# A change to a kernel

A Trainium2 kernel in raw Bass. Each change is traced through the code before it is run; then its result is given, and at the end why.

## The inputs

From the reference program:

~~~python
D_MODEL = 1024
BATCH = 1
SEQ = 256
DEPTH = 2
GRID_W = 64
CTX_LEN = 256
ROPE_THETA = 10000.0
NORM_EPS = 1e-6
SUBLN_EPS = 1e-5
LN_EPS = 1e-5
Q_BLOCK = 128
A_GROUPS = 8
A_WIDTH = D_MODEL // 2
A_GROUP_DIM = A_WIDTH // A_GROUPS
A_CHUNK = 128
B_HEADS = 4
B_HEAD_DIM = 64
B_V_DIM = 2 * B_HEAD_DIM
B_WIDTH = B_HEADS * B_V_DIM
B_QK = B_HEADS * 2 * B_HEAD_DIM
EVEN_IN = 3 * A_WIDTH + 2 * B_QK + 2 * B_WIDTH
EVEN_MIX = A_WIDTH + B_WIDTH
EVEN_SPLITS = (A_WIDTH, 2 * A_WIDTH, 3 * A_WIDTH, 3 * A_WIDTH + B_QK,
               3 * A_WIDTH + 2 * B_QK, 3 * A_WIDTH + 2 * B_QK + B_WIDTH)
C_HEADS = 8
C_NOPE = 128
C_ROPE = 64
C_V = 128
C_Q_RANK = 256
C_KV_RANK = 128
C_WIDTH = C_HEADS * C_V
ODD_IN = C_Q_RANK + C_KV_RANK + C_ROPE + C_WIDTH
ODD_SPLITS = (C_Q_RANK, C_Q_RANK + C_KV_RANK, C_Q_RANK + C_KV_RANK + C_ROPE)
N_EVEN = (DEPTH + 1) // 2
N_ODD = DEPTH // 2
F32 = jnp.float32
HEAD_DIM = 64
HEADS_A = 8
HEADS_B = 8
HEADS_C = 8
WIDTH = HEADS_A * HEAD_DIM
def setup_inputs(seed=0):
    out = dict(first_inputs(seed))
    for name, value in second_inputs(seed + 1).items():
        if name != "x":
            out[name + "_2"] = value
    return out
def setup_inputs(seed=0):
    import zlib
    import numpy as np
    out = dict(_drawn_inputs(seed))
    spreads = {}
    factors = {'norm_w': 8.0,
     'ada_b': 5.768,
     'a_bs': 8.0,
     'a_ln_w': 8.0,
     'a_ln_b': 8.0,
     'b_lq1': 8.0,
     'b_lk1': 4.053,
     'b_lq2': 189.136,
     'b_lk2': 8.0,
     'b_subln_w': 8.0,
     'c_q_norm_w': 8.0,
     'c_wq_b': 2.697,
     'c_kv_norm_w': 8.0,
     'final_w': 2.702,
     'norm_gain_2': 4.118,
     'forget_bias_2': 2.866}
    for name, (base, spread) in spreads.items():
        noise = np.random.default_rng([zlib.crc32(name.encode()), seed]).standard_normal(out[name].shape)
        drawn = base * np.exp(spread * noise) if base else spread * noise
        out[name] = __import__('jax').numpy.asarray(drawn.astype(out[name].dtype))
    for name, factor in factors.items():
        out[name] = (out[name] * factor).astype(out[name].dtype)
    return out
~~~

## The kernel

This version passes the check below. Parts that the changes do not touch are left out, as marked.

~~~python
from contextlib import ExitStack
import numpy as np
import concourse.bass as bass
import concourse.mybir as mybir
F32 = mybir.dt.float32
F32R = mybir.dt.float32r
I32 = mybir.dt.int32
ALU = mybir.AluOpType
ACT = mybir.ActivationFunctionType
AX_X = mybir.AxisListType.X
P = 128
D = 1024
KT = D // P
SEQ = 256
TOK = 512
LAT, CTX = slice(0, SEQ), slice(SEQ, TOK)
NORMED, EARLY = (LAT, CTX), (CTX, LAT)
GRID_W = 64
NORM_EPS = 1e-6
# ... lines 20 to 27 left out
QK_SCALE = 0.125
# ... lines 29 to 33 left out
MERGE0 = MISC0 + N_SMALL
IDX_SCALE = float(HEADS) ** -0.5 * float(HEAD_DIM) ** -0.5
TOPK = 64
LAYERS_2 = 2
MASKED = -1e30
# ... lines 39 to 46 stand in the diff
NTRIP = 12
def constants():
    pos = np.arange(SEQ)
    half = B_HEAD_DIM // 2
    inv = np.float32(10000.0) ** (-np.arange(0, half, 2, dtype=np.float32) / np.float32(half))
    row = (pos // GRID_W).astype(np.float32)[:, None] * inv[None, :]
    col = (pos % GRID_W).astype(np.float32)[:, None] * inv[None, :]
# ... lines 54 to 88 left out
    for half in range(2):
# ... lines 90 to 95 left out
    last = {"av": "act", "au": "act", "bv": "act", "bq": "act", "bk": "act", "az": "dve", "bz": "dve", "eout": "dve",
            "ckv": "act", "kr": "act", "cq": "act", "cz": "dve", "oout": "dve",
            "qi": "act", "q": "act", "k": "act", "g": "dve", "out": "dve"}
# ... lines 99 to 117 left out
C0, C1, C2 = len(L0_CHUNKS), len(L1_CHUNKS), len(B2_CHUNKS)
B1_CHUNKS = L0_CHUNKS + L1_CHUNKS
CB = C0 + C1
NADA = 3 * KT
# ... lines 122 to 126 left out
RB = CB
# ... lines 128 to 137 left out
G2_OF = {(k, i): g for g, (k, i, e, c) in enumerate(G2)}
# ... lines 139 to 173 left out
MIX_ORDER = [i for s in sorted(L0_SPLITS) for i in L0_SPLITS[s]]
# ... lines 175 to 181 left out
HALVED = 5
# ... lines 183 to 190 left out
FEW_SLOT, LOG_SLOT, ROWS_SLOT, DECAY_SLOT = 9, 18, 20, 21
NORM_SLOT = {1: (0, 1), 2: (2, 3, 4), 3: (5, 6, 7)}
X_SLOT = {52 + k: k for k in range(KT)}
DECAY_ROWS = (0, 64, 96)
# ... lines 195 to 200 stand in the diff
ROPE_ORDER = [name for _, name in ROPE_ORDER]
def rope_number(pair):
    return ROPE_ORDER.index(("k", pair))
def rope_free(pair):
# ... lines 205 to 240 left out
TB, NT2 = len(TR1), len(TR2)
# ... lines 242 to 248 left out
def weight_source(t, name, i, layer=None):
    def cols(w, c0, n):
        return w.rearrange("(k p) m -> p k m", p=P)[:, :, c0:c0 + n]
# ... lines 252 to 263 left out
    if name == "cz":
        return cols(ow, C_Q_RANK + C_KV_RANK + C_ROPE + P * i, P)
    if name == "wkv":
        return cols(t["c_wkv_b"][0], WEL * i, WEL)
    if name == "wq":
        return cols(t["c_wq_b"][0], 2 * C_QH * i, 2 * C_QH)
    if name == "oout":
        return cols(t["odd_w_out"][0], P * i, P)
# ... lines 272 to 277 stand in the diff
    if name == "qi":
        return cols(w, IDX0 + P * i, P)
    if name == "misc":
        return cols(w, MISC0, N_SMALL)
    if name == "merge":
        b, half, j = i
        return cols(w, MERGE0 + BRANCH_ORDER[b] * D + 512 * half, 512)[:, 2 * j:2 * j + 2, :]
# ... lines 285 to 299 left out
def build_program(nc, t, out):
    with ExitStack() as ctx:
# ... lines 302 to 305 left out
        def sem(name):
            return ctx.enter_context(nc.semaphore(name))
# ... lines 308 to 311 left out
        x_t = sb("x_t", [P, KT, TOK])
        h_hi, h_lo = sb("h_hi", [P, KT, TOK], F32R), sb("h_lo", [P, KT, TOK], F32R)
        raw = sb("raw", [P, NRAW, WEL])
        w_hi, w_lo = sb("w_hi", [P, NSPLIT, WEL], F32R), sb("w_lo", [P, NSPLIT, WEL], F32R)
        work = sb("work", [P, 12288])
        const = sb("const", [P, K_END])
        ones = sb("ones", [P, P])
        vec = sb("vec", [P, V_END])
# ... lines 320 to 322 left out
        scr = sb("scr", [P, 2, TOK])
# ... lines 324 to 334 left out
        col = sb("col", [P, 4, 4])
        gain2_0 = sb("gain2_0", [P, KT])
        small = sb("small", [P, 64])
# ... lines 338 to 340 left out
        ident = const[:, K_ID:K_ID + P]
# ... lines 342 to 390 left out
        qi_h, ki_h = x_t[:, 0:4, CTX], x_t[:, 4, CTX]
        g_hi = m_hi[:, 0:NTRIP * SEQ].rearrange("p (t n) -> p t n", t=NTRIP)
        g_lo = m_lo[:, 0:NTRIP * SEQ].rearrange("p (t n) -> p t n", t=NTRIP)
        fbias = sb("fbias", [P, LAYERS_2, HEADS])
        pick = sb("pick", [P, HEADS], F32R)
        decays = [h_hi[:, 0, EARLY[lay]] for lay in range(LAYERS_2)]
        misc_raw = prob[:, :, :].rearrange("p a (k m) -> p (a k) m", m=P)[:, :, 0:N_SMALL]
# ... lines 398 to 404 stand in the diff
        vec_in, ident_in, const_in, ws_in, ln_in, lam_in, misc_in, stored = (
            sem("vec_in"), sem("ident_in"), sem("const_in"), sem("ws_in"), sem("ln_in"), sem("lam_in"),
            sem("misc_in"), sem("stored"))
        ones_set, eps_set, lam_set = sem("ones_set"), sem("eps_set"), sem("lam_set")
# ... lines 409 to 413 left out
        hi_done, lo_done = sem("hi_done"), sem("lo_done")
        proj_done, half_done = sem("proj_done"), sem("half_done")
        freed = {"act": sem("freed_act"), "dve": sem("freed_dve")}
        tr_done, tr_free = sem("tr_done"), sem("tr_free")
        sq_done, sq_added = sem("sq_done"), sem("sq_added")
        x_squared = sem("x_squared")
        stat_mm, col_set, rs_set = sem("stat_mm"), sem("col_set"), sem("rs_set")
# ... lines 421 to 444 left out
        decay_set = sem("decay_set")
        is_done, is_relu, is_acc = sem("is_done"), sem("is_relu"), sem("is_acc")
        sc2_done, neg_set, exp2_set, prob2_set, pv2_done, o2_set = (
            sem("sc2_done"), sem("neg_set"), sem("exp2_set"), sem("prob2_set"), sem("pv2_done"), sem("o2_set"))
# ... lines 449 to 456 stand in the diff
        def layer_gain(lay, k):
            c = V_GAIN2 + KT * lay + k
            return vec[:, c:c + 1] if lay else gain2_0[:, k:k + 1]
        def square_sums(s, nt):
            return sc[:, 1, 0:nt] if s in (2, 3) else ac[:, 0:nt]
        def token_tile(cols, n):
            return slice(cols.start + P * n, cols.start + P * n + P)
        def merge_turned(lay, half, n):
# ... lines 465 to 472 stand in the diff
            if r >= RB:
                return B2_CHUNKS[(r - RB) % C2][0]
            return B1_CHUNKS[r][0]
        def source_at(r):
            if r >= RB:
                return weight_source(t, *B2_CHUNKS[(r - RB) % C2], (r - RB) // C2)
            return weight_source(t, *B1_CHUNKS[r])
        vec_sources = ((V_C, t["c"].rearrange("a (k p) -> (a k) p", p=P)),
                       (V_CCTX, t["c_ctx"].rearrange("(k p) -> k p", p=P)),
                       (V_NORM, t["norm_w"].rearrange("l (k p) -> (l k) p", p=P)),
# ... lines 483 to 489 stand in the diff
        def ada_bank(n):
            if n >= ADA_FIRST:
                return bank(G1_OF[("ada", n)]), bank(G1_OF[("adat", n)])
            place = (sc[:, 1, :], ac[:, :])[n % 2]
            return place, place
        def sums_ready(n):
            return (ada_summed, n + 1) if n < ADA_FIRST else (proj_done, G1_OF[("ada", n)] + 1)
# ... lines 497 to 500 left out
        def group_bank_free(eng, g, lay):
            groups, free = (G1, FREE1) if lay is None else (G2, FREE2)
            if g >= NBANK:
                who = groups[g - NBANK][2]
                base = 0 if lay is None else FREED1[who] + lay * FREED2[who]
                eng.wait_ge(freed[who], base + free[g - NBANK])
        def proj_ready(eng, g, lay):
            eng.wait_ge(proj_done, (g if lay is None else GB + lay * NG2 + g) + 1)
        def freed_at(g, lay):
            groups, free = (G1, FREE1) if lay is None else (G2, FREE2)
            who = groups[g][2]
            return freed[who], (0 if lay is None else FREED1[who] + lay * FREED2[who]) + free[g]
        def weights_used(eng, r):
# ... lines 514 to 519 stand in the diff
            else:
                eng.wait_ge(proj_done, LAST_GROUP[before] + 1)
        def split_slot(r):
            return w_hi[:, r % NSPLIT, :], w_lo[:, r % NSPLIT, :]
        def split_views(r):
            name = chunk_at(r)
            kt, cols = (KT, P) if name == "kr" else chunk_shape(name)
# ... lines 527 to 542 left out
        def flat_len(r):
            kt, cols = chunk_shape(chunk_at(r))
            return kt * cols
        @block.sync
        def _(sp):
            sp.dma_start(const[:, K_ID:K_ID + P], t["consts"][:, K_ID:K_ID + P]).then_inc(ident_in, 16)
            for n in range(2):
                sp.dma_start(x_tok[:, n, :], t["x"][0, P * n:P * n + P, :]).then_inc(x_in[n], 16)
                sp.dma_start(x_tok[:, 2 + n, :], t["ctx"][0, P * n:P * n + P, :]).then_inc(x_in[2 + n], 16)
            def load_raw(r):
                if r >= NRAW:
                    sp.wait_ge(lo_done, r - NRAW + 1)
                src = source_at(r)
                dst = raw[:, r % NRAW, 0:flat_len(r)].rearrange("p (k m) -> p k m", k=src.shape[1])
                sp.dma_start(dst, src).then_inc(landed[r % NRAW], 16)
            def load_ada(n):
                if n >= NADA_RAW:
                    sp.wait_ge(*sums_ready(n - NADA_RAW))
# ... lines 561 to 569 left out
            load_raw(0)
            load_raw(1)
            load_ada(2)
            load_raw(2)
            for n in range(3, ADA_FIRST):
# ... lines 575 to 580 stand in the diff
                    for a, b in ((0, K_ID), (K_ID + P, K_END)):
                        sp.dma_start(const[:, a:b], t["consts"][:, a:b]).then_inc(const_in, 16)
                    for j, name in enumerate(("b_lq1", "b_lk1", "b_lq2", "b_lk2")):
                        sp.dma_start(lamt[:, j, :], t[name].broadcast_to([P, B_HEAD_DIM])).then_inc(lam_in, 16)
                    for lay in range(LAYERS_2):
                        sp.dma_start(fbias[:, lay, :], t["forget_bias_2"][lay:lay + 1].broadcast_to([P, HEADS]))\
                            .then_inc(lam_in, 16)
                    sp.dma_start(lnw, t["a_ln_w"].broadcast_to([P, A_WIDTH])).then_inc(ln_in, 16)
                    sp.dma_start(lnb, t["a_ln_b"].broadcast_to([P, A_WIDTH])).then_inc(ln_in, 16)
                    by_half = t["a_bs"][0].rearrange("(m e) q -> e m q", e=2)
                    for e in range(2):
# ... lines 592 to 601 stand in the diff
            pool.memset(cond32[:], 0.0).then_inc(cond_zero, 1)
            pool.memset(ones[:], 1.0).then_inc(ones_set, 1)
            pool.memset(eps_rms[:], NORM_EPS).then_inc(eps_set, 1)
            pool.memset(eps_ln[:], LN_EPS).then_inc(eps_set, 1)
            pool.wait_ge(tr_done, TB)
# ... lines 607 to 611 left out
        def _(act):
            steps = [0]
            def after(ins):
                steps[0] += 1
                ins.then_inc(act_step, 1)
                act.wait_ge(act_step, steps[0])
            def split_hi(r):
                if r >= RB + LAYERS_2 * C2:
                    return
                act.wait_ge(landed[r % NRAW], 16 * (r // NRAW + 1))
                if r >= NSPLIT:
                    weights_used(act, r)
                for src, hi, _ in split_pieces(r):
                    last = nc.scalar.activation(hi, src, ACT.Copy)
                last.then_inc(hi_done, 1)
# ... lines 627 to 630 left out
            def norm_hi(u, k, cols, shift):
                act.wait_ge(n_tmp, u + 1)
                if shift is None:
                    nc.scalar.activation(h_hi[:, k, cols], ntmp[:, u % 4, :], ACT.Copy).then_inc(n_hi, 1)
# ... lines 635 to 637 left out
            def turned(use, dst, src):
                act.wait_ge(tr_done, use + 1)
                nc.scalar.activation(dst, src, ACT.Copy).then_inc(tr_free, 1)
            def early_h_hi(lay, k):
                if k == 0 and lay == 0:
                    act.wait_ge(gain_set, 1)
                nc.scalar.activation(h_hi[:, k, EARLY[lay]], x_t[:, k, LAT], ACT.Copy, scale=layer_gain(lay, k))\
                    .then_inc(early_hi, 1)
# ... lines 646 to 718 left out
            def l0_evacuate(c):
# ... lines 720 to 729 left out
                elif kind in ("bq", "bk"):
                    n = 2 * i + (kind == "bk")
                    scale = QK_SCALE if kind == "bq" else 1.0
# ... lines 733 to 741 left out
            def l0_exp(u):
                nk = TOK if u % 4 < 2 else SEQ
                for a in range(2):
# ... lines 745 to 748 left out
                    nc.scalar.activation(expd[:, a, 0:nk], sc[:, a, 0:nk], ACT.Exp, bias=small[:, n % 8:n % 8 + 1],
                                         accum_out=small[:, 8 + n % 8:9 + n % 8]).then_inc(exp_set, 1)
# ... lines 751 to 801 left out
            for m in range(KT + 1):
                if m >= 1:
                    cols = slice(0, TOK) if m <= HALVED else LAT
# ... lines 805 to 861 left out
            for s in range(L1_IN + L1_DRAIN):
# ... lines 863 to 890 left out
                if s in L1_PAIR:
                    for u in (2 * L1_PAIR[s], 2 * L1_PAIR[s] + 1):
# ... lines 893 to 895 left out
                        nc.scalar.activation(expd[:, u % 2, :], sc[:, u % 2, :], ACT.Exp, bias=small[:, n % 8:n % 8 + 1],
                                             accum_out=small[:, 8 + n % 8:9 + n % 8]).then_inc(exp_set, 1)
            for m in range(KT + 1):
                if 1 <= m < KT:
                    split_hi(C0 + L1_IN + m + AHEAD)
                if m >= 1:
# ... lines 902 to 904 left out
                    nc.scalar.activation(scr[:, (m - 1) % 2, SEQ:TOK], x_t[:, m - 1, LAT], ACT.Square,
                                         scale=vec[:, V_FINAL + m - 1:V_FINAL + m]).then_inc(sq_done, 1)
                if m == MISC_M:
                    misc_split_hi(0)
            for lay in range(LAYERS_2):
                def h_evacuate(c):
                    for kind, i, _ in chunk_groups(*B2_CHUNKS[c]):
# ... lines 912 to 918 left out
                        elif kind in ("q", "k"):
                            scale = QK_SCALE if kind == "q" else 1.0
                            if BRANCH_ORDER[i // 4] == FORGET:
                                dst = q_h if kind == "q" else k_h
                                nc.scalar.activation(dst[:, i % NQK, :], src, ACT.Copy, scale=scale).then_inc(freed["act"], 1)
                            else:
                                h_rope_input(rope_free(i), kind == "k", scale, src)
                        elif kind == "v":
                            b, n = i
                            if b:
                                act.wait_ge(pv2_done, lay * NTRIP + 4 * b)
                            nc.scalar.activation(v_h[:, n, :], bank(g), ACT.Copy).then_inc(freed["act"], 1)
                        elif kind == "g":
                            if i >= 2:
                                act.wait_ge(*freed_at(G2_OF[("g", i - 2)], lay))
                            if i < 2:
                                act.wait_ge(is_acc, lay * 16 + (12 if i == 0 else 16))
                            nc.scalar.activation(tanh[:, i % 2, 0:SEQ], src, ACT.Tanh, scale=0.5).then_inc(tanh_set, 1)
                        elif kind == "merge":
                            b, half, n = i
                            q = 3 * half + b
                            if q >= 2:
                                act.wait_ge(*freed_at(G2_OF[("y", ((q - 2) % 3, (q - 2) // 3, n))], lay))
                            nc.scalar.activation(gate_h[:, gate_slot(b, half, n), :], bank(g), ACT.Tanh, scale=0.5)\
                                .then_inc(freed["act"], 1)
                def h_rope_input(n, place, scale, src):
                    act.wait_ge(rope_out, ROPES1 + lay * ROPES2 + n)
                    nc.scalar.activation(rope[:, int(place), :], src, ACT.Copy, scale=scale).then_inc(freed["act"], 1)
                def h_turned(use):
# ... lines 948 to 954 left out
                    elif kind == "mt":
                        _, tiles, hi, _ = merge_turned(lay, *i)
                        act.wait_ge(tr_done, at + 1)
                        nc.scalar.activation(hi, tiles, ACT.Copy, scale=0.5).then_inc(tr_free, 1)
                    else:
                        if i >= 2:
                            act.wait_ge(pv2_done, lay * NTRIP + i // 2)
                        turned(at, prob_t[:, i % 2, 0:384], src[:, 0:384])
                split_hi(pos(0, lay) + AHEAD)
                act.wait_ge(misc_mm, lay + 1)
                act.wait_ge(rope_out, ROPES1 + lay * ROPES2)
                nc.scalar.activation(misc_sb, ac[few_rows, 0:SEQ], ACT.Copy).then_inc(misc_set, 1)
                nc.scalar.activation(ki_h[0:HEAD_DIM, :], ac[0:HEAD_DIM, 0:SEQ], ACT.Copy)
# ... lines 968 to 973 stand in the diff
                    t = VALUE_SLOT.get(s - 1)
                    if t is not None:
                        act.wait_ge(pv2_done, lay * NTRIP + t + 1)
                        nc.scalar.activation(o_h[:, t, :], ac[:, SEQ * (t % 2):SEQ * (t % 2) + SEQ], ACT.Copy).then_inc(o2_set, 1)
                    if s >= 2 and s - 2 < C2 and s <= B2_IN + 1 and B2_CHUNKS[s - 2][0] == "g":
                        i = B2_CHUNKS[s - 2][1]
                        act.wait_ge(og_set, lay * NTRIP + i + 1)
                        nc.scalar.activation(g_hi[:, i, :], ntmp[:, 2 * (i % 2) + 1, :], ACT.Copy).then_inc(g_hi_set, 1)
# ... lines 982 to 987 left out
                    if s == LOG_SLOT:
# ... lines 989 to 991 left out
                        nc.scalar.activation(lfa, lfa, ACT.Ln, bias=ones[:, 0:1]).then_inc(fe_set, 1)
# ... lines 993 to 995 left out
                    if s in IDX_SLOT:
                        m = IDX_SLOT[s]
                        act.wait_ge(is_done, lay * (HEADS // 2) + m + 1)
                        if m == 3:
                            act.wait_ge(*freed_at(G2_OF[("g", 0)], lay))
                        for n in (2 * m, 2 * m + 1):
                            if n >= 2:
                                act.wait_ge(is_acc, lay * 16 + 2 * (n - 1))
                            nc.scalar.activation(relu[:, n % 2, :], sc[:, n % 2, 0:384], ACT.Relu).then_inc(is_relu, 1)
                    t = PAIR_SLOT.get(s)
                    if t is not None:
                        for u in (2 * t, 2 * t + 1):
                            if u >= 2:
                                act.wait_ge(tr_done, TB + lay * NT2 + TR2_OF[("p", u - 2)] + 1)
                            for i, (a, b) in enumerate(((0, 128), (128, 384))):
                                act.wait_ge(neg_set, lay * 48 + 2 * u + i + 1)
                                j = 2 * (u % 4) + i
                                nc.scalar.activation(expd[:, u % 2, a:b], neg_s[:, u % 2, a:b], ACT.Exp, scale=-1.0,
                                                     bias=small[:, j:j + 1], accum_out=small[:, 8 + j:9 + j])\
                                    .then_inc(exp2_set, 1)
                        for u in (2 * t, 2 * t + 1):
                            act.wait_ge(recip_set, lay * 24 + u + 1)
                            for i, (a, b) in enumerate(((0, 128), (128, 384))):
# ... lines 1019 to 1045 stand in the diff
            def after(ins):
                steps[0] += 1
                ins.then_inc(dve_step, 1)
                dve.wait_ge(dve_step, steps[0])
            def split_lo(r):
                if r >= RB + LAYERS_2 * C2:
                    return
                dve.wait_ge(hi_done, r + 1)
                for src, hi, lo in split_pieces(r):
                    last = nc.vector.tensor_tensor(lo, src, hi.bitcast(F32), ALU.subtract)
                last.then_inc(lo_done, 1)
            rotations = [0]
            def add_square(s, k, n):
                dve.wait_ge(sq_done, KT * (s - 1) + k + 1)
                if k in (0, KT - 1):
                    return
                if k == 1 and rotations[0]:
                    dve.wait_ge(rope_out, rotations[0])
                if k >= 2:
                    dve.wait_ge(sq_added, (KT - 2) * (s - 1) + k - 1)
                nc.vector.tensor_tensor(rs_t[:, 0:n], scr[:, 0, 0:n] if k == 1 else rs_t[:, 0:n], scr[:, k % 2, 0:n], ALU.add)\
                    .then_inc(sq_added, 1)
            def newton(y, term, v):
                after(nc.vector.scalar_tensor_tensor(term, y, -0.5, y, ALU.mult, ALU.mult))
                after(nc.vector.tensor_tensor(term, term, v, ALU.mult))
                return nc.vector.scalar_tensor_tensor(y, term, 1.5, y, ALU.add, ALU.mult)
# ... lines 1072 to 1086 left out
            def norm_rsqrt(s, nt):
                v, term, y = col[:, 0, 0:nt], col[:, 1, 0:nt], col[:, 2, 0:nt]
                if s:
                    dve.wait_ge(stat_mm, s)
# ... lines 1091 to 1093 left out
            def two_norms_rsqrt(s, nt):
                v, term, y = col[:, 0, 0:2 * nt], col[:, 1, 0:2 * nt], col[:, 2, 0:2 * nt]
# ... lines 1096 to 1147 left out
            def ada_finish(n):
                q = ADA_QUANTUM[n]
                layer, m0 = q // 12, 2 * (q % 12)
                dve.wait_ge(*sums_turned(n))
                col = V_ADAB + NADA * layer + m0
# ... lines 1153 to 1229 left out
            def product_lo(i):
                n = MIX_ORDER.index(i)
                dve.wait_ge(m_hi_set, n + 1)
                cols = slice(TOK * i, TOK * i + TOK)
                nc.vector.tensor_tensor(m_lo[:, cols], prod_e[:, n % NMIX, :], m_hi[:, cols].bitcast(F32), ALU.subtract)\
                    .then_inc(m_lo_set, 1)
            def head_rsqrt(j):
                dve.wait_ge(tr_free, TR1_OF[("hs", j)] + 1)
                v, term, y, sums = (lnst[:, r, :] for r in range(4))
# ... lines 1239 to 1328 left out
            def l1_tmp(v):
                k, half = norm_tile(1, v)
                cols, rows = ((LAT, sc[:, 0, LAT]), (CTX, ctx_rows))[half]
# ... lines 1332 to 1467 left out
            for lay in range(LAYERS_2):
                masks = (mask[:, P:SEQ], mask)
                def h_evacuate(c):
                    for kind, i, _ in chunk_groups(*B2_CHUNKS[c]):
# ... lines 1472 to 1484 left out
                        elif kind == "y":
# ... lines 1486 to 1493 left out
                            if b:
                                dve.wait_ge(*freed_at(g, lay))
                                add = nc.vector.tensor_tensor(acc_h[:, n, :], acc_h[:, n, :], dst, ALU.add)
# ... lines 1497 to 1522 left out
                def head_scores(u):
# ... lines 1524 to 1527 left out
                    for i, (a, b) in enumerate(tile_cols):
                        bias = sel[:, a:b] if branch == SELECT else masks[i]
                        col = 2 * (u % 4) + i
# ... lines 1531 to 1549 left out
                for s in range(B2_IN + B2_DRAIN):
# ... lines 1551 to 1581 left out
                    if s - 1 in MERGE_TURN:
                        for n in range(2):
                            use, tiles, hi, lo = merge_turned(lay, MERGE_TURN[s - 1], n)
                            dve.wait_ge(tr_free, use + 1)
                            nc.vector.scalar_tensor_tensor(lo, tiles, 0.5, hi.bitcast(F32), ALU.mult, ALU.subtract)\
                                .then_inc(mg_lo, 1)
# ... lines 1588 to 1598 left out
                    if s == FEW_SLOT:
                        dve.wait_ge(tr_free, TB + lay * NT2 + TR2_OF[("misc", 0)] + 1)
# ... lines 1601 to 1618 left out
                    if s == DECAY_SLOT + 1:
                        dve.wait_ge(tr_free, TB + lay * NT2 + TR2_OF[("cf", 0)] + 1)
# ... lines 1621 to 1627 left out
                    if s == MISC_SLOT and lay + 1 < LAYERS_2:
                        misc_split_lo(lay + 1)
                    if s in IDX_SLOT:
                        index_add(2 * IDX_SLOT[s])
                        index_add(2 * IDX_SLOT[s] + 1)
                    if s in TOPK_SLOTS:
# ... lines 1634 to 1640 stand in the diff
                        h_evacuate(B2_IN + m - 1)
                    if 2 <= m < KT:
# ... lines 1643 to 1660 stand in the diff
                if use >= 2:
                    pe.wait_ge(tr_free, use - 1)
            def products(dst, term, first, final):
                lh, ll, rh, rl = term
                nc.tensor.matmul(dst, lh, rh, start=first, stop=False)
                nc.tensor.matmul(dst, lh, rl, start=False, stop=False)
                return nc.tensor.matmul(dst, ll, rh, start=False, stop=final)
            def chunk_terms(kind, i, c, lay):
                wh, wl = split_views(pos(c, lay))
# ... lines 1670 to 1695 left out
            def project(c, lay=None, part=(0.0, 1.0), moving=None, order=range(KT)):
                chunks = B1_CHUNKS if lay is None else B2_CHUNKS
                of = G1_OF if lay is None else G2_OF
                if part[0] == 0:
                    pe.wait_ge(lo_done, pos(c, lay) + 1)
                for kind, i, _ in chunk_groups(*chunks[c]):
                    g = of[(kind, i)]
                    terms, n = chunk_terms(kind, i, c, lay)
                    kt = len(terms)
                    k0, k1 = int(part[0] * kt), int(part[1] * kt)
                    if k0 == 0:
                        group_bank_free(pe, g, lay)
                    for n_k in range(k0, k1):
                        k = order[n_k]
                        if moving is not None:
                            pe.wait_ge(moving[0], moving[1](k))
                        last = products(bank(g)[:, 0:n], terms[k], n_k == 0, n_k == kt - 1)
                    if k1 == kt:
                        last.then_inc(proj_done, 1)
            def project_tokens(c, lay):
                kind, (*out_cols, j) = B2_CHUNKS[c]
                b = out_cols[0]
                wh, wl = split_views(pos(c, lay))
# ... lines 1719 to 1722 left out
                for n in range(2):
# ... lines 1724 to 1726 left out
                    for e in range(2):
# ... lines 1728 to 1730 left out
                        else:
                            tok = token_tile(NORMED[lay], n)
                            rows = h_hi[:, k, tok], h_lo[:, k, tok]
                        last = products(bank(g), (*rows, wh[:, e, :], wl[:, e, :]), k == 0, k == kt - 1)
                    if k == kt - 1:
                        last.then_inc(proj_done, 1)
                if is_partial(*B2_CHUNKS[c]):
                    last.then_inc(half_done, 1)
            def condition(n):
# ... lines 1740 to 1749 left out
                last.then_inc(ada_summed if n < ADA_FIRST else proj_done, 1)
            def condition_turn(n):
# ... lines 1752 to 1756 left out
                last.then_inc(ada_turned if n < ADA_FIRST else proj_done, 1)
            def sum_squares(s, nt):
                pe.wait_ge(sq_added, (KT - 2) * s)
                sums = square_sums(s, nt)
                for i in range(nt):
                    nc.tensor.matmul(sums[:, i:i + 1], rs_t[:, P * i:P * i + P], ones[:, 0:1], start=(i == 0), stop=False)
                pe.wait_ge(sq_done, KT * s)
                for i in range(nt):
                    last = nc.tensor.matmul(sums[:, i:i + 1], scr[:, (KT - 1) % 2, P * i:P * i + P], ones[:, 0:1], start=False,
                                            stop=(i == nt - 1))
                last.then_inc(stat_mm, 1)
            def spread(s, nt):
                pe.wait_ge(col_set, s + 1)
                for i in range(nt):
                    last = nc.tensor.matmul(sc[:, 0, P * i:P * i + P], col[:, 2, i:i + 1].broadcast_to([P, P]), ident,
# ... lines 1772 to 1778 stand in the diff
                pe.wait_ge(x_in[n], 16)
            def held_part(pair, chunks):
                for c in chunks:
                    project(c, part=(2 * pair / KT, (2 * pair + 2) / KT), moving=(n_lo, lambda k: 2 * k + 2))
# ... lines 1783 to 1807 left out
            def l0_scores(u):
                h, i = u // 4, u % 4
                keys = slice(0, TOK) if i < 2 else CTX
                if i == 0:
                    pe.wait_ge(rope_out, 2 * h + 2)
                    pe.wait_ge(*freed_at(G1_OF[("bk", h)], None))
# ... lines 1814 to 1821 left out
            def turn_probs(use, ready, src, nk):
                pe.wait_ge(*ready)
# ... lines 1824 to 1913 left out
            early, ready = 7 / KT, (m_lo_set, lambda k: MIX_ORDER.index(k) + 1)
# ... lines 1915 to 1918 left out
            def half_project(m, cols, dst):
                wh, wl = split_views(pos(L0_IN + m, None))
# ... lines 1921 to 1978 left out
            for s in range(L1_IN):
# ... lines 1980 to 1983 left out
                if s < L1_IN:
                    name = L1_CHUNKS[s][0]
                    ready = None
                    if name == "ckv":
                        ready = (n_lo, lambda k: 3 * KT + k + 1)
                    elif name == "wkv":
                        ready = (lat_lo, lambda k: 2)
                    elif name == "wq":
                        ready = (lat_lo, lambda k: 1)
# ... lines 1993 to 2015 left out
                    elif s == 3:
                        project(C0 + s, part=(0.0, 0.75))
                        pe.wait_ge(ctx_col, 1)
                        for i in range(2):
                            last = nc.tensor.matmul(ctx_rows[:, P * i:P * i + P], col[:, 2, 2 + i:3 + i].broadcast_to([P, P]),
                                                    ident, start=True, stop=True)
# ... lines 2022 to 2043 left out
            for lay in range(LAYERS_2):
# ... lines 2045 to 2102 left out
                def turn_merged(half, n):
                    use = TR2_OF[("mt", (half, n))]
                    bank_t = turn2_bank(use)
                    if half:
                        pe.wait_ge(mg_lo, lay * 4 + n + 1)
                    pe.wait_ge(mg_set, lay * 4 + 2 * half + n + 1)
                    for m in range(4):
                        last = nc.tensor.transpose(bank_t[:, P * m:P * m + P], acc_h[:, n, P * m:P * m + P], ident)
                    last.then_inc(tr_done, 1)
                for s in range(B2_IN):
# ... lines 2113 to 2119 left out
                    ready = None
                    if (kind, i) == ("q", 0):
                        ready = (n_lo, lambda k: 4 * KT + lay * KT + k + 1)
# ... lines 2123 to 2126 left out
                    if s == 0:
                        bank_t = turn2_bank(TR2_OF[("misc", 0)])
                        pe.wait_ge(tr_free, TB + lay * NT2)
# ... lines 2130 to 2140 left out
                    if s - 1 in PAIR_SLOT:
                        for v in (2 * PAIR_SLOT[s - 1], 2 * PAIR_SLOT[s - 1] + 1):
                            bank_t = turn2_bank(TR2_OF[("p", v)])
                            pe.wait_ge(prob2_set, lay * 48 + 2 * v + 2)
                            for j in range(3):
                                last = nc.tensor.transpose(bank_t[:, P * j:P * j + P], expd[:, v % 2, P * j:P * j + P], ident)
                            last.then_inc(tr_done, 1)
                    if s in VALUE_SLOT:
                        pair_values(VALUE_SLOT[s])
# ... lines 2150 to 2164 stand in the diff
                project(B2_IN + 1, lay, part=(0.0, 0.5))
                turn_merged(1, 1)
                project(B2_IN + 2, lay, part=(0.0, 0.5))
# ... lines 2168 to 2182 stand in the diff
        'w_out_2', 'final_gain_2']
_OUTS = [((1, SEQ, D), 'float32')]
def kernel(**inputs):
    import numpy as _np
# ... lines 2187 to 2201 left out
~~~

## The check

Each version is built for the chip and then run in the instruction-level simulator with its race detector on. The run must end, and the outputs must be finite and agree with the reference within bounds. A version can fail by a data race, a semaphore race, a deadlock, NaN or inf, wrong values, a read of memory that it has not written, or a refusal by the build. The simulator fills memory that was never written with NaN and refuses most reads of bytes that still belong to an earlier tile.

## Change 1, to the kernel above

~~~diff
--- before.py
+++ after.py
@@ -39,8 +39,8 @@
 TAKEN = -3e38
 NRAW, NSPLIT, NBANK = 4, 3, 3
 WEL = 1024
-V_C, V_CCTX, V_NORM, V_ADAB, V_FINAL, V_GAIN2, V_FGAIN2, V_SUBLN, V_QN, V_KVN, V_END = (
-    0, 8, 16, 32, 80, 88, 104, 112, 113, 115, 116)
+V_C, V_CCTX, V_NORM, V_ADAB, V_FINAL, V_GAIN2, V_SUBLN, V_QN, V_KVN, V_END = (
+    0, 8, 16, 32, 80, 88, 104, 105, 107, 108)
 K_AXC, K_AXS, K_PRC, K_PRS, K_ID, K_MASK, K_CUM, K_END = 0, 256, 512, 768, 1024, 1152, 1408, 1664
 CAUSAL, FORGET, SELECT = 0, 2, 1
 BRANCH_ORDER = (CAUSAL, FORGET, SELECT)
@@ -195,6 +195,9 @@
 N_DECAY = 104
 B2_IN, B2_DRAIN = C2 - KT, 2
 MERGE_TURN = {B2_CHUNKS.index(("branch", (2, half, 1))) + (2, 1)[half]: half for half in range(2)}
+LAST = LAYERS_2 - 1
+RESIDUAL_SLOT = {60 + 2 * n: n for n in range(4)}
+GAIN_SLOT = 2 * C2 - 10
 ROPES1, ROPES2 = 2 * B_HEADS + 1 + 4, 1 + 2 + 8
 ROPE_ORDER = sorted([(KI_SLOT, "ki")] + [(s, ("qi", i)) for s, i in QI_SLOT.items()]
                     + [(s + 1, c) for s, c in enumerate(B2_CHUNKS) if c[0] == "k" and BRANCH_ORDER[c[1] // 4] != FORGET])
@@ -272,6 +275,8 @@
     if name == "branch":
         b, half, j = i
         return cols(t["w_branch_2"][layer, BRANCH_ORDER[b]], 512 * half, 512)[:, 2 * j:2 * j + 2, :]
+    if name == "out" and layer == LAST:
+        return cols(t["w_out_2"][layer], 512 * (i // 4), 512)[:, 2 * (i % 4):2 * (i % 4) + 2, :]
     if name == "out":
         return cols(t["w_out_2"][layer], P * i, P)
     w = t["w_in_2"][layer]
@@ -398,7 +403,8 @@
         misc_parts = [w[:, 3072:3072 + KT * N_SMALL].rearrange("p (k m) -> p k m", k=KT) for w in (m_hi, m_lo)]
         misc_split = [(misc_raw, *misc_parts)]
         y_tok = work[:, 0:2048].rearrange("p (i c) -> p i c", i=2)
-        y_cm = work[:, 2048:4096].rearrange("p (k n) -> p k n", k=KT)
+        last_gain = work[:, 3072:4096]
+        y_squares = small[:, 40:44]
         pj, sc, tr, ac = ps("pj", [P, NBANK, 512]), ps("sc", [P, 2, 512]), ps("tr", [P, 2, 512]), ps("ac", [P, 512])
         landed = [sem(f"landed{i}") for i in range(NRAW)]
         x_in = [sem(f"x_in{n}") for n in range(4)]
@@ -449,8 +455,9 @@
         recip_set = sem("recip_set")
         og_set, g_hi_set, g_lo_set = sem("og_set"), sem("g_hi_set"), sem("g_lo_set")
         mg_set, mg_lo = sem("mg_set"), sem("mg_lo")
-        y_gain, y_turned, y_act, y_dve = sem("y_gain"), sem("y_turned"), sem("y_act"), sem("y_dve")
-        last_mean, last_root = sem("last_mean"), sem("last_root")
+        x_turned, x_copied, gain_in, out_used = sem("x_turned"), sem("x_copied"), sem("gain_in"), sem("out_used")
+        y_sq, y_gained, y_act, y_dve = sem("y_sq"), sem("y_gained"), sem("y_act"), sem("y_dve")
+        last_mean, last_root, last_set = sem("last_mean"), sem("last_root"), sem("last_set")
         block = ctx.enter_context(nc.Block())
         def bank(g):
             return pj[:, g % NBANK, :]
@@ -465,8 +472,10 @@
             use = TB + lay * NT2 + TR2_OF[("mt", (half, n))]
             tiles = (slice(None), slice(4 * half, 4 * half + 4), token_tile(EARLY[lay], n))
             return use, tr[:, use % 2, :].rearrange("p (m q) -> p m q", m=4), h_hi[tiles], h_lo[tiles]
-        def y_bank(i, half):
-            return (tr, sc)[half][:, i, :]
+        def y_group(half, n):
+            return G2_OF[("out", 2 * half + n)]
+        def y_cols(half):
+            return slice(512 * half, 512 * half + 512)
         def pos(c, lay):
             return c if lay is None else RB + lay * C2 + c
         def chunk_at(r):
@@ -483,7 +492,6 @@
                        (V_ADAB, t["ada_b"].rearrange("l (k p) -> (l k) p", p=P)),
                        (V_FINAL, t["final_w"].rearrange("(k p) -> k p", p=P)),
                        (V_GAIN2, t["norm_gain_2"].rearrange("l (k p) -> (l k) p", p=P)),
-                       (V_FGAIN2, t["final_gain_2"].rearrange("(k p) -> k p", p=P)),
                        (V_SUBLN, t["b_subln_w"]),
                        (V_QN, t["c_q_norm_w"].rearrange("l (k p) -> (l k) p", p=P)),
                        (V_KVN, t["c_kv_norm_w"]))
@@ -514,6 +522,8 @@
             before = r - NSPLIT
             if L0_IN + HALVED <= before < L0_IN + KT:
                 eng.wait_ge(ctx_done, before - L0_IN - HALVED + 1)
+            elif before >= RB + LAST * C2 + B2_IN:
+                eng.wait_ge(out_used, before - (RB + LAST * C2 + B2_IN) + 1)
             elif before >= RB and is_partial(*B2_CHUNKS[(before - RB) % C2]):
                 lay, c = divmod(before - RB, C2)
                 eng.wait_ge(half_done, lay * len(PARTIALS) + PARTIALS.index(c) + 1)
@@ -575,6 +585,10 @@
                 load_ada(n)
             for r in range(3, RB + LAYERS_2 * C2):
                 load_raw(r)
+                if r == RB + GAIN_SLOT:
+                    sp.wait_ge(og_set, LAYERS_2 * NTRIP)
+                    sp.dma_start(last_gain, t["final_gain_2"][0:D].rearrange("(a d) -> a d", a=1).broadcast_to([P, D]))\
+                        .then_inc(gain_in, 16)
                 if r - 2 in ADA_OF_SLOT:
                     load_ada(ADA_OF_SLOT[r - 2])
                 if r == 6:
@@ -592,10 +606,9 @@
                         sp.dma_start(bias_s.rearrange("p (m q) -> p m q", m=4)[64 * e:64 * e + 64],
                                      by_half[e:e + 1].broadcast_to([64, 4, P])).then_inc(ln_in, 16)
                     sp.dma_start(ws_raw, t["a_ws"][0].rearrange("g p q -> p g q")).then_inc(ws_in, 16)
-            for i, half, ready in ((0, 0, y_dve), (0, 1, y_act), (1, 0, y_dve)):
+            for i, half, ready in ((0, 0, y_act), (0, 1, y_dve), (1, 1, y_dve)):
                 sp.wait_ge(ready, i + 1)
-                sp.dma_start(out[0, P * i:P * i + P, 512 * half:512 * half + 512],
-                             y_tok[:, i, 512 * half:512 * half + 512]).then_inc(stored, 16)
+                sp.dma_start(out[0, P * i:P * i + P, y_cols(half)], y_tok[:, i, y_cols(half)]).then_inc(stored, 16)
             sp.wait_ge(stored, 64)
         @block.gpsimd
         def _(pool):
@@ -968,6 +981,10 @@
                 nc.scalar.activation(ki_h[HEAD_DIM:P, :], ac[0:HEAD_DIM, 0:SEQ], ACT.Copy).then_inc(misc_set, 1)
                 n_turn2 = 0
                 for s in range(B2_IN + B2_DRAIN):
+                    if lay == LAST and s - 1 in RESIDUAL_SLOT:
+                        n = RESIDUAL_SLOT[s - 1]
+                        act.wait_ge(x_turned, n + 1)
+                        nc.scalar.activation(y_tok[:, n % 2, y_cols(n // 2)], sc[:, n % 2, :], ACT.Copy).then_inc(x_copied, 1)
                     while n_turn2 < NT2 and TURNS2[n_turn2][0] == s - 1:
                         h_turned(n_turn2)
                         n_turn2 += 1
@@ -1019,27 +1036,37 @@
                                 j = 16 + 2 * (u % 4) + i
                                 nc.scalar.activation(expd[:, u % 2, a:b], expd[:, u % 2, a:b], ACT.Copy, scale=small[:, j:j + 1])\
                                     .then_inc(prob2_set, 1)
-                for m in range(KT + 1):
+                for m in range(KT + 1 if lay < LAST else 0):
                     if 1 <= m < KT:
                         split_hi(pos(B2_IN + m, lay) + AHEAD)
                     if m >= 1:
                         act.wait_ge(*freed_at(G2_OF[("out", m - 1)], lay))
-                        if lay + 1 < LAYERS_2:
-                            early_h_hi(lay + 1, m - 1)
+                        early_h_hi(lay + 1, m - 1)
                         square(3 + lay, m - 1, x_t[:, m - 1, LAT], SEQ).then_inc(sq_done, 1)
-                        if (lay, m) == (LAYERS_2 - 1, 2):
-                            nc.scalar.activation(small[:, 61:62], ones[:, 0:1], ACT.Sqrt)
-                        if lay == LAYERS_2 - 1:
-                            nc.scalar.activation(y_cm[:, m - 1, :], x_t[:, m - 1, LAT], ACT.Copy,
-                                                 scale=vec[:, V_FGAIN2 + m - 1:V_FGAIN2 + m]).then_inc(y_gain, 1)
-            act.wait_ge(last_mean, 1)
-            nc.scalar.activation(col[:, 3, 0:2], col[:, 0, 0:2], ACT.Sqrt).then_inc(last_root, 1)
-            act.wait_ge(y_turned, KT)
-            act.wait_ge(col_set, 3 + LAYERS_2)
-            for i in range(2):
-                nc.scalar.activation(y_tok[:, i, 512:1024], y_bank(i, 1), ACT.Copy, scale=col[:, 2, i:i + 1]).then_inc(y_act, 1)
+            def last_square(half, n):
+                act.wait_ge(*freed_at(y_group(half, n), LAST))
+                nc.scalar.activation(scr[:, n, :], y_tok[:, n, y_cols(half)], ACT.Square,
+                                     accum_out=y_squares[:, 2 * half + n:2 * half + n + 1]).then_inc(y_sq, 1)
+            def last_scale(n):
+                act.wait_ge(y_gained, n + 1)
+                act.wait_ge(last_set, n + 1)
+                nc.scalar.activation(y_tok[:, n, y_cols(0)], y_tok[:, n, y_cols(0)], ACT.Copy, scale=col[:, 2, n:n + 1])\
+                    .then_inc(y_act, 1)
+            split_hi(pos(B2_IN + 3, LAST))
+            nc.scalar.activation(small[:, 61:62], ones[:, 0:1], ACT.Sqrt)
+            split_hi(pos(B2_IN + 4, LAST))
+            last_square(0, 0)
+            split_hi(pos(B2_IN + 5, LAST))
+            split_hi(pos(B2_IN + 6, LAST))
+            last_square(0, 1)
+            split_hi(pos(B2_IN + 7, LAST))
+            for n in range(2):
+                last_square(1, n)
+                act.wait_ge(last_mean, n + 1)
+                nc.scalar.activation(col[:, 3, n:n + 1], col[:, 0, n:n + 1], ACT.Sqrt).then_inc(last_root, 1)
+                last_scale(n)
             act.wait_ge(y_act, 2)
-            nc.scalar.dma_start(out[0, P:2 * P, 512:1024], y_tok[:, 1, 512:1024]).then_inc(stored, 16)
+            nc.scalar.dma_start(out[0, P:2 * P, y_cols(0)], y_tok[:, 1, y_cols(0)]).then_inc(stored, 16)
         @block.vector
         def _(dve):
             steps = [0]
@@ -1634,7 +1661,7 @@
                         select_round(TOPK_SLOTS.index(s))
                     if s == TOPK_SLOTS[-1] + 1:
                         selection()
-                for m in range(KT + 1):
+                for m in range(KT + 1 if lay < LAST else 0):
                     if m == KT:
                         add_square(3 + lay, m - 2, SEQ)
                     if m >= 1:
@@ -1643,18 +1670,45 @@
                         add_square(3 + lay, m - 2, SEQ)
                     if 1 <= m < KT:
                         split_lo(pos(B2_IN + m, lay) + AHEAD)
-                    if m >= 1 and lay + 1 < LAYERS_2:
+                    if m >= 1:
                         early_h_lo(lay + 1, m - 1)
-                add_square(3 + lay, KT - 1, SEQ)
-            v, term, y, root = (col[:, r, 0:2] for r in range(4))
-            dve.wait_ge(stat_mm, 2 + LAYERS_2)
-            nc.vector.tensor_scalar(v, square_sums(2 + LAYERS_2, 2), 1.0 / D, NORM_EPS, ALU.mult, ALU.add).then_inc(last_mean, 1)
-            dve.wait_ge(last_root, 1)
-            after(nc.vector.reciprocal(y, root))
-            newton(y, term, v).then_inc(col_set, 1)
-            dve.wait_ge(col_set, 3 + LAYERS_2)
-            for i in range(2):
-                nc.vector.tensor_scalar(y_tok[:, i, 0:512], y_bank(i, 0), col[:, 2, i:i + 1], None, ALU.mult).then_inc(y_dve, 1)
+                if lay < LAST:
+                    add_square(3 + lay, KT - 1, SEQ)
+            def last_residual(half, n):
+                if (half, n) == (0, 0):
+                    dve.wait_ge(x_copied, 4)
+                g = y_group(half, n)
+                proj_ready(dve, g, LAST)
+                nc.vector.tensor_tensor(y_tok[:, n, y_cols(half)], bank(g), y_tok[:, n, y_cols(half)], ALU.add)\
+                    .then_inc(freed["dve"], 1)
+            def last_gained(n):
+                dve.wait_ge(y_sq, n + 1)
+                part = nc.vector.tensor_scalar(col[:, 1, 2 + n:3 + n], y_squares[:, n:n + 1], 1.0 / D, NORM_EPS, ALU.mult, ALU.add)
+                after(part)
+                nc.vector.tensor_tensor(y_tok[:, n, y_cols(0)], y_tok[:, n, y_cols(0)], last_gain[:, y_cols(0)], ALU.mult)\
+                    .then_inc(y_gained, 1)
+            split_lo(pos(B2_IN + 3, LAST))
+            split_lo(pos(B2_IN + 4, LAST))
+            last_residual(0, 0)
+            split_lo(pos(B2_IN + 5, LAST))
+            last_residual(0, 1)
+            split_lo(pos(B2_IN + 6, LAST))
+            dve.wait_ge(gain_in, 16)
+            last_gained(0)
+            split_lo(pos(B2_IN + 7, LAST))
+            last_gained(1)
+            for n in range(2):
+                v, term, y, root = (col[:, r, n:n + 1] for r in range(4))
+                last_residual(1, n)
+                dve.wait_ge(y_sq, 2 + n + 1)
+                nc.vector.scalar_tensor_tensor(v, y_squares[:, 2 + n:3 + n], 1.0 / D, col[:, 1, 2 + n:3 + n], ALU.mult, ALU.add)\
+                    .then_inc(last_mean, 1)
+                dve.wait_ge(last_root, n + 1)
+                after(nc.vector.reciprocal(y, root))
+                newton(y, term, v).then_inc(last_set, 1)
+                dve.wait_ge(last_set, n + 1)
+                nc.vector.scalar_tensor_tensor(y_tok[:, n, y_cols(1)], y_tok[:, n, y_cols(1)], y, last_gain[:, y_cols(1)],
+                                               ALU.mult, ALU.mult).then_inc(y_dve, 1)
         @block.tensor
         def _(pe):
             def turn_bank(use):
@@ -1772,7 +1826,7 @@
                                             start=True, stop=True)
                 last.then_inc(rs_set, 1)
             pe.wait_ge(ident_in, 16)
-            pe.wait_ge(vec_in, 16 * 10)
+            pe.wait_ge(vec_in, 16 * 9)
             nc.tensor.transpose(tr[:, 0, 0:V_END], vec_rows[0:V_END, :], const[0:V_END, K_ID:K_ID + V_END]).then_inc(tr_done, 1)
             pe.wait_ge(ones_set, 1)
             for n in range(4):
@@ -2150,15 +2204,18 @@
                     if s in MERGE_TURN:
                         for n in range(2):
                             turn_merged(MERGE_TURN[s], n)
-                def turn_output(k):
-                    pe.wait_ge(y_gain, k + 1)
-                    if k == 0:
-                        pe.wait_ge(tr_free, TB + LAYERS_2 * NT2)
-                        pe.wait_ge(neg_set, LAYERS_2 * 48)
-                    for i in range(2):
-                        last = nc.tensor.transpose(y_bank(i, k // 4)[:, P * (k % 4):P * (k % 4) + P],
-                                                   y_cm[:, k, P * i:P * i + P], ident)
-                    last.then_inc(y_turned, 1)
+                    if lay == LAST and s in RESIDUAL_SLOT:
+                        n = RESIDUAL_SLOT[s]
+                        if n == 0:
+                            pe.wait_ge(neg_set, LAYERS_2 * 48)
+                        if n >= 2:
+                            pe.wait_ge(x_copied, n - 1)
+                        for m in range(4):
+                            last = nc.tensor.transpose(sc[:, n % 2, P * m:P * m + P],
+                                                       x_t[:, 4 * (n // 2) + m, token_tile(LAT, n % 2)], ident)
+                        last.then_inc(x_turned, 1)
+                if lay == LAST:
+                    continue
                 merged = (mg_lo, lambda k: lay * 4 + 2 * (k // 4) + 2)
                 project(B2_IN, lay, part=(0.0, 0.5), moving=merged)
                 turn_merged(1, 0)
@@ -2168,15 +2225,34 @@
                 project(B2_IN, lay, part=(0.5, 1.0), moving=merged)
                 project(B2_IN + 1, lay, part=(0.5, 1.0))
                 project(B2_IN + 2, lay, part=(0.5, 1.0))
-                for m in range(2, KT):
-                    if m > 2:
-                        project(B2_IN + m, lay)
-                    if lay == LAYERS_2 - 1:
-                        turn_output(m - 2)
-                if lay == LAYERS_2 - 1:
-                    turn_output(KT - 2)
-                    sum_squares(3 + lay, 2)
-                    turn_output(KT - 1)
+                for m in range(3, KT):
+                    project(B2_IN + m, lay)
+            def last_products(half, j, n):
+                r = pos(B2_IN + 4 * half + j, LAST)
+                wh, wl = (w.rearrange("p (k m) -> p k m", k=2) for w in split_slot(r))
+                g = y_group(half, n)
+                pe.wait_ge(lo_done, r + 1)
+                if j == 0:
+                    group_bank_free(pe, g, LAST)
+                if half == 0 and j % 2 == 0:
+                    pe.wait_ge(mg_lo, LAST * 4 + j + n + 1)
+                tok = token_tile(EARLY[LAST], n)
+                for e in range(2):
+                    k = 2 * j + e
+                    last = products(bank(g), (h_hi[:, k, tok], h_lo[:, k, tok], wh[:, e, :], wl[:, e, :]), k == 0, k == KT - 1)
+                if j == 3:
+                    last.then_inc(proj_done, 1)
+                elif n == 1:
+                    last.then_inc(out_used, 1)
+            for half, in_pairs in ((0, ((0,), (1,), (2, 3))), (1, ((0,), (1, 2, 3)))):
+                for js in in_pairs:
+                    for n in range(2):
+                        for j in js:
+                            last_products(half, j, n)
+                    if (half, js) == (0, (0,)):
+                        turn_merged(1, 0)
+                    if (half, js) == (0, (1,)):
+                        turn_merged(1, 1)
 _INS = ['x', 'c', 'ctx', 'c_ctx', 'norm_w', 'ada_w', 'ada_b', 'even_w_in', 'a_ws', 'a_bs', 'a_ln_w', 'a_ln_b',
         'b_lq1', 'b_lk1', 'b_lq2', 'b_lk2', 'b_subln_w', 'even_w_out', 'odd_w_in', 'c_q_norm_w', 'c_wq_b',
         'c_kv_norm_w', 'c_wkv_b', 'odd_w_out', 'final_w', 'norm_gain_2', 'w_in_2', 'forget_bias_2', 'w_branch_2',
~~~

### Trace

1. The hunks, in order.
 - Constants: `V_FGAIN2` is dropped; `V_SUBLN, V_QN, V_KVN, V_END` become 104, 105, 107, 108.
 - `LAST`, `RESIDUAL_SLOT` and `GAIN_SLOT` are new.
 - `weight_source`: the last layer's "out" chunk becomes two k-tiles by 512 columns.
 - Buffers: `y_cm` gives way to `last_gain = work[:, 3072:4096]` and `y_squares = small[:, 40:44]`.
 - Semaphores: `y_gain`, `y_turned` go; `x_turned, x_copied, gain_in, out_used, y_sq, y_gained, last_set` come.
 - Helpers: `y_bank` gives way to `y_group` and `y_cols`; `vec_sources` loses one entry.
 - `weights_used` gains an `out_used` branch.
 - Sync: a `last_gain` DMA, and new store order.
 - Scalar engine: residual copies, then a last-layer tail with `last_square`, `last_scale` and `split_hi` calls.
 - Vector engine: a matching tail. TensorE: `vec_in` 16*9, residual transposes into `sc`, and `last_products` in place of the last projections.

2. Vector constants. The sources were ten (c, c_ctx, norm, ada_b, final, gain2, fgain2, subln, qn, kvn) and are now nine; `pe.wait_ge(vec_in, 16 * 9)` matches. Widths: gain2 88 to 104 is 16 rows, subln 1 row, qn 2 rows, kvn 1 row, so 104, 105, 107, 108 are right.

3. Weight shape. For `i` in 0..7 the source takes columns `512 * (i // 4)` and k-tiles `2 * (i % 4)` and the next. That is 2 x 512 = 1024 elements, equal to `WEL`. `load_raw` takes `k=src.shape[1]` = 2 over `flat_len`, which is 8 x 128 = 1024 if "out" keeps its usual shape. `split_pieces` is left out; with a flat copy the view `"p (k m) -> p k m", k=2` in `last_products` agrees with the raw layout.

4. Residual. `x_t[:, 4*(n//2)+m, token_tile(LAT, n%2)]` for m in 0..3 fills one 2 KiB bank `sc[:, n%2, :]`. For n = 2, `x_copied >= 1` frees bank 0; for n = 3, `x_copied >= 2` frees bank 1. The scalar engine's copies write `y_tok[:, n%2, y_cols(n//2)]` after `x_turned >= n+1`, and `dve.wait_ge(x_copied, 4)` stands before the first add. `neg_set >= 96` covers the earlier vector reads of `sc` scores. These hold on the printed lines.

5. Norm arithmetic. `y_squares` columns 0 and 1 hold half 0 and columns 2 and 3 hold half 1. `col[:, 1, 2+n]` takes half 0's mean plus eps, guarded by `after(part)`, and v adds half 1. For each n, `last_mean >= n+1`, `last_root >= n+1` and `last_set >= n+1` chain the steps. `last_scale(n)` waits for `y_gained >= n+1` and `last_set >= n+1`. The half 0 gain multiply waits for `y_sq`, so the squares have been read first. No fault here.

6. Question: does the new `weights_used` branch count what `last_products` increments? Let index q be `r - pos(B2_IN, LAST)`, 0 to 7, since B2_IN + 8 = C2. With `NSPLIT` = 3, chunk q reuses the slot of q - 3, and the wait is `out_used >= (q - 3) + 1`:
 - q = 3 waits for 1;
 - q = 4 waits for 2;
 - q = 5 waits for 3;
 - q = 6 waits for 4;
 - q = 7 waits for 5.
 The first `if` in the chain covers only the early `L0_IN` chunks, so these all reach the new `elif`.

7. The increments are
 `if j == 3: last.then_inc(proj_done, 1)` / `elif n == 1: last.then_inc(out_used, 1)`.
 So chunks 3 and 7 (j = 3) never raise `out_used`. TensorE issues its work in the order of `in_pairs`:
 - half 0, (0,): n0, n1, out_used = 1;
 - half 0, (1,): n0, n1, out_used = 2;
 - half 0, (2, 3): n0 j2, n0 j3, n1 j2 (out_used = 3), n1 j3;
 - half 1, (0,): n0, n1, out_used = 4;
 - half 1, (1, 2, 3): n0 j1, n0 j2, n0 j3, then n1 j1 (out_used = 5), n1 j2 (6), n1 j3.

8. Running the waits. Chunk 3 (needs 1) is split after the first pair, in time for n0 j3 of half 0. Chunk 4 (needs 2) and chunk 5 (needs 3) are reached. Chunk 6 needs 4, which arrives after half 1 j0 n1; this is later than chunk 3's slot is really free, but chunk 6 is first read at half 1 n0 j2, after that increment, so it closes without a stall for ever.

9. Chunk 7 needs `out_used >= 5`. The fifth increment sits on half 1, n = 1, j = 1. Before it in TensorE's program comes half 1, n = 0, j = 3, which starts with `pe.wait_ge(lo_done, r + 1)` for chunk 7. That `lo_done` comes from `split_lo(pos(B2_IN + 7, LAST))`, which waits for `hi_done` from `split_hi(pos(B2_IN + 7, LAST))`, which first runs `weights_used` and waits for `out_used >= 5`. Matmuls keep program order (the Trainium skill's TensorE page: MATMULs start and complete in program order), and the queue's semaphore wait cannot be passed by the later n = 1 products, so this is a cycle.

10. Could another line raise `out_used`? It is created in this diff and its only `then_inc` is the one in `last_products`. Could chunk 7 be split elsewhere? `lo_done` counts one per chunk, and the printed tails call chunk 3 to 7 once each; the split loop before the tail runs with AHEAD, whose last layer part ends at chunk 2, as the tail's start at `B2_IN + 3` shows. Could the first-branch test divert r? Its bounds lie far below `RB`. So the count stays at 4.

11. Other engines at that point. The scalar engine has passed `last_square(0, 1)` and stands at `split_hi` for chunk 7. The vector engine has done `last_gained(0)` and waits for `hi_done`. Sync waits for `y_dve`, or for an earlier store. Nothing moves `out_used` from 4 to 5. The chunk 7 raw load is not the blocker: it waits only for chunk 3's `lo_done`.

12. Remaining place. The `last_gain` DMA waits for `og_set >= 24` while later weight loads queue behind it; the slot of the last "g" chunk is left out, so that is not settled here and is not needed.

13. Weighing. The cycle of steps 6 to 9 uses only printed lines and small counts, and it is met on every schedule: five increments are demanded of a counter that can reach four before the demander releases TensorE. No earlier race or value fault was found. The forecast is that the run stops with TensorE, the scalar engine and the vector engine waiting on each other during the second half of the last output projection.

Verdict before the run: it deadlocks (chance of passing: 4 in 100).

### Result

The version deadlocked.

~~~text
DeadlockException: Deadlock detected!
simulate(): machine quiescent with 56 timeline(s) still parked — deadlock:
  core 0 I-13590: parked on SemWait { wait: SyncWait { sync_type: semaphore, id: 137, ant_name: Some("lo_done"), wait_mode: sem_ge_imm, wait_value: Some(254), wait_reg: None }, receive_overhead_ns: 29 }
  core 0 I-1360
~~~

## Trying a fix

Step 9 found this fault: the parked `lo_done` wait for 254 is likely chunk 7's, behind `out_used >= 5`, while only four increments can precede it. A repair must count chunk 4 as the fourth and guard chunk 3's slot by the `proj_done` that chunk 3 raises instead.

~~~diff
--- before.py
+++ after.py
@@ -523,6 +523,9 @@
             if L0_IN + HALVED <= before < L0_IN + KT:
                 eng.wait_ge(ctx_done, before - L0_IN - HALVED + 1)
+            elif before == RB + LAST * C2 + B2_IN + 3:
+                proj_ready(eng, y_group(0, 1), LAST)
             elif before >= RB + LAST * C2 + B2_IN:
-                eng.wait_ge(out_used, before - (RB + LAST * C2 + B2_IN) + 1)
+                used = before - (RB + LAST * C2 + B2_IN) + 1
+                eng.wait_ge(out_used, used - 1 if used > 4 else used)
             elif before >= RB and is_partial(*B2_CHUNKS[(before - RB) % C2]):
                 lay, c = divmod(before - RB, C2)
~~~

Chunk 6 now waits for the group that ends with chunk 3's last product, and chunk 7 waits for the fourth `out_used`, raised before half 1, n = 0, j = 3. Both increments follow the last use of the slot, so neither wait adds a race. The remaining risk lies in left-out code: the group numbering of "out", the split of its raw layout, and the `og_set` wait ahead of the gain load. These look consistent with the printed lines. Chance of passing: 85 in 100.

The patched version passed the check.

The run confirms that each wait is reached and that the values agree; the patched version was not run on a chip. The patch cures the fault. Each changed wait ends at the slot's last use, so no order beyond the reuse is added and no part of the change is given up. The lines for chunks 3 and 4 were run together, so neither is proven alone. The try is too strict where it says that a repair must guard chunk 3's slot by `proj_done`: by steps 7 and 8 the old wait of chunk 6 for the fourth `out_used` is reached, and that increment comes after chunk 3's last use. By these counts only the target of chunk 7 had to change. The forecast leaned on left-out numbering and split lines, and the pass bears this out.

## Why change 1 failed

The rule comes from the code: a wait must not demand an increment that follows, on the raising engine, something depending on that wait. The Trainium skill's TensorE page adds that matmuls keep program order, so a chip would hang too (not run). Before the change these chunks seem to have taken the `else` branch, where `LAST_GROUP[before]` looks up a `proj_done` target, by its name that of the chunk's own last group, so no index had to match a count of increments. The definitions of `is_partial` and `LAST_GROUP` are left out, so this is inferred.

The trace in hindsight. The forecast was right. Step 9, on the counts of steps 6 and 7, decided it.

Step 11 is loose in "Sync waits for `y_dve`, or for an earlier store": the second case holds. Sync's first store entry is `(0, 0, y_act)`, so with all loads issued it waits for `y_act` at 1, which `last_scale(0)` has not raised.

Step 3 rested on the left-out `split_pieces`, and step 10 inferred where the earlier splits end from the tail's start at `B2_IN + 3`. Step 12 left the `og_set` wait open; the patched version keeps that wait and does not hang, so it settles that doubt.

To carry over. When a slot-reuse wait is computed from a chunk index, list which chunks really raise that semaphore, since a chunk that raises another one shifts every later target. Then check that each target is reached before the raising engine needs the chunk being waited for.
